# A change to a kernel

A Trainium2 kernel in raw Bass. Each change is traced through the code before it is run; then its result is given, and at the end why.

## The inputs

From the reference program:

~~~python
D_MODEL = 1024
BATCH = 1
SEQ = 1024
DEPTH = 1
RET_HEADS = 4
RET_DK = 128
RET_DV = 256
RET_CHUNK = 128
SWA_HEADS = 8
SWA_KV_HEADS = 2
SWA_DH = 64
WINDOW = 128
D_FF = 4 * D_MODEL
EPS = 1e-6
RET_QK = RET_HEADS * RET_DK
RET_V = RET_HEADS * RET_DV
SWA_Q = SWA_HEADS * SWA_DH
SWA_KV = SWA_KV_HEADS * SWA_DH
IN_SPLITS = (RET_QK, RET_QK, RET_V, RET_V, SWA_Q, SWA_KV, SWA_KV, D_MODEL, D_MODEL)
D_IN = sum(IN_SPLITS)
SPLIT_IDX = tuple(int(i) for i in np.cumsum(IN_SPLITS)[:-1])
MIX_WIDTH = D_MODEL
POOL_WIDTH = MIX_WIDTH // 2
POOL_WINDOWS = (2, 4, 8, 16)
N_POOL_GROUPS = len(POOL_WINDOWS)
POOL_GROUP_WIDTH = POOL_WIDTH // N_POOL_GROUPS
ATTN_WIDTH = MIX_WIDTH - POOL_WIDTH
HEAD_DIM = 64
N_HEADS = ATTN_WIDTH // HEAD_DIM
IN_WIDTH = POOL_WIDTH + 3 * ATTN_WIDTH + N_HEADS
D_FF_2 = 4 * D_MODEL
BLOCK_Q = 128
LN_EPS = 1e-5
NEG_INF = -1e30
ALPHA = float((2.0 * DEPTH) ** 0.25)
BETA = float((8.0 * DEPTH) ** -0.25)
_drawn_inputs = setup_inputs
def setup_inputs(seed=0):
    out = dict(first_inputs(seed))
    for name, value in second_inputs(seed + 1).items():
        if name != "x":
            out[name + "_2"] = value
    return out
def setup_inputs(seed=0):
    import zlib
    import numpy as np
    out = dict(_drawn_inputs(seed))
    spreads = {}
    factors = {'post_mix_norm': 3.557,
     'pre_mlp_norm': 4.133,
     'post_mlp_norm': 4.521,
     'b_f_2': 4.328,
     'pool_scale_2': 3.191,
     'ln2_b_2': 2.667}
    for name, (base, spread) in spreads.items():
        noise = np.random.default_rng([zlib.crc32(name.encode()), seed]).standard_normal(out[name].shape)
        drawn = base * np.exp(spread * noise) if base else spread * noise
        out[name] = __import__('jax').numpy.asarray(drawn.astype(out[name].dtype))
    for name, factor in factors.items():
        out[name] = (out[name] * factor).astype(out[name].dtype)
    return out
~~~

## The kernel

This version passes the check below. Parts that the changes do not touch are left out, as marked.

~~~python
from contextlib import ExitStack
import numpy as np
import concourse.bass as bass
from concourse import mybir
F32 = mybir.dt.float32
F32R = mybir.dt.float32r
BF16 = mybir.dt.bfloat16
ACT = mybir.ActivationFunctionType
ALU = mybir.AluOpType
T = 1024
D = 1024
NT = 8
ALPHA = float(2.0 ** 0.25)
EPS = 1e-6
LN_EPS = 1e-5
NEG = -1e30
# ... lines 17 to 23 stand in the diff
    c[:, 0:128] = np.eye(128)
    c[:, 128:256] = np.where(i[None, :] > i[:, None], NEG, 0.0)
    for h in range(4):
        lg = np.log(1.0 - 2.0 ** (-5.0 - h))
        diff = i[None, :] - i[:, None]
        c[:, 256 + 128 * h:384 + 128 * h] = np.where(diff >= 0, np.exp(lg * np.maximum(diff, 0)), 0.0) * 128 ** -0.5
        c[:, 768 + 128 * h:896 + 128 * h] = np.exp(lg * (i + 1.0))[None, :]
# ... lines 31 to 36 stand in the diff
        b[:, h, :] = np.where((dist >= 0) & (dist < 128), -(2.0 ** -(h + 1.0)) * dist, NEG)
    return c.astype(np.float32), b.reshape(128, 2048).astype(np.float32)
class Engine:
    def __init__(self, sem, e):
        self.sem, self.e, self.count, self.seen = sem, e, 0, {}
    def wait(self, *tokens):
        for t in tokens:
            if t is None:
                continue
            sem, value = t
            if self.seen.get(id(sem), 0) >= value:
                continue
            self.seen[id(sem)] = value
            if self.e is not None:
                self.e.wait_ge(sem, value)
    def do(self, f, *tokens):
        self.wait(*tokens)
        self.count += 1
        if self.e is not None:
            f(self.e).then_inc(self.sem, 1)
        return (self.sem, self.count)
    def run(self, f):
        if self.e is not None:
            f(self.e)
    def now(self):
# ... lines 62 to 71 stand in the diff
class Pipeline:
    def __init__(self, n, *stages):
        self.n, self.stages, self.step = n, stages, 0
    def push(self, *_):
        for lag in reversed(range(len(self.stages))):
            t = self.step - lag
            if 0 <= t < self.n:
                self.stages[lag](t)
        self.step += 1
        if self.step == self.n:
            for _ in range(len(self.stages) - 1):
                self.push()
def interleave(main, side, ratio):
    live = [main, side]
    credit = 0.0
    while live:
        if main in live:
            credit += 1.0
            try:
                next(main)
            except StopIteration:
                live.remove(main)
        else:
            credit += 1e9
        while side in live and credit >= ratio:
            credit -= ratio
            try:
                next(side)
            except StopIteration:
                live.remove(side)
            if main not in live:
                credit = 1e9
def build(nc, wp, x_in, rows, small, cst, swab, poolw, wf, out, sg, cd, yd):
    args = (wp, x_in, rows, small, cst, swab, poolw, wf, out, sg, cd, yd)
    with ExitStack() as ctx:
# ... lines 107 to 109 left out
        for reg, name in ((block.sync, "sp"), (block.scalar, "act"), (block.vector, "dve"), (block.gpsimd, "pool"),
                          (block.tensor, "pe")):
            @reg
            def _(e, name=name):
                said.append(program(nc, ctx, bank_t, made, sems, name, e, *args))
    assert all(d == said[0] for d in said)
    return said[0]
def program(nc, ctx, bank_t, made, sems, turn, engine, wp, x_in, rows, small, cst, swab, poolw, wf, out, sg, cd, yd):
    base = (nc.sbuf_base + 31) // 32 * 32
    def at(name, kb, shape, dt=F32):
        if name not in made:
            made[name] = nc.alloc_sbuf_tensor_at(name, shape, dt, offset=base + int(kb * 1024))
        return made[name]
# ... lines 123 to 126 left out
    banks = Banks(bank_t)
    pe, act, dve, pool, sp = (Engine(sem(f"s_{n}"), engine if n == turn else None) for n in ("pe", "act", "dve", "pool", "sp"))
    descs = []
    mark = {}
    XO, WO, RO, HO, CO, FO = 0, 32, 72, 84, 148, 149.625
    X = at("X", XO, [128, NT, D])
    whi = [at(f"whi{i}", WO + 4 * i, [128, 1024], F32R) for i in range(SLOTS)]
    wlo = [at(f"wlo{i}", WO + 20 + 4 * i, [128, 1024], F32R) for i in range(SLOTS)]
    raw = [at(f"raw{i}", RO + 4 * i, [128, 1024]) for i in range(RAWS)]
    ident = at("ident", CO, [128, 128])
    identb = at("identb", CO + 0.5, [128, 128], BF16)
    maskb = at("maskb", CO + 0.75, [128, 128], BF16)
    st = at("st", CO + 1, [128, 160])
    def H(name):
        return at(name + "hi", HO, [128, NT, T], F32R), at(name + "lo", HO + 32, [128, NT, T], F32R)
    def dma(dst, src, s, value, *tokens):
        sp.wait(*tokens)
        sp.run(lambda e: e.dma_start(dst, src).then_inc(s, 16))
        return (s, value)
    loads = {}
    def load(name, dst, src, *tokens):
        s = loads.setdefault(name, [sem("l_" + name), 0])
        s[1] += 16
# ... lines 150 to 160 stand in the diff
        a = act.do(lambda e: e.activation(whi[s][:, :], r[:, :], ACT.Copy), fetched[n], slot_free.get(n - SLOTS))
        b = dve.do(lambda e: e.tensor_tensor(out=wlo[s][:, :], in0=r[:, :], in1=whi[s][:, :].bitcast(F32),
                                             op=ALU.subtract), a)
        split_tok[n] = (a, b)
        fetch(n + RAWS)
    def ahead(limit):
        while W["split"] < min(limit, NPIECES):
            split(W["split"])
            W["split"] += 1
    def piece(*desc):
        n = W["cur"]
        W["cur"] += 1
        descs.append(desc)
        ahead(n + 1)
        pe.wait(*split_tok[n])
        return n
    def done(n, token):
        slot_free[n] = token
        ahead(n + SLOTS + 1)
    def hl(n):
        return whi[n % SLOTS], wlo[n % SLOTS]
    def mm3(out, sh, sl, mh, ml, first, last):
        pe.run(lambda e: e.matmul(out, sh, mh, start=first, stop=False))
        pe.run(lambda e: e.matmul(out, sh, ml, start=False, stop=False))
        f = lambda e: e.matmul(out, sl, mh, start=False, stop=last)
        if last:
            return pe.do(f)
        pe.run(f)
    def half_product(n, half, hi, lo, evac, *ready):
        wh, wl = hl(n)
        b, P, free = banks.take()
        pe.wait(free, *ready)
        for k in range(8):
            tok = mm3(P[:, :], wh[:, 128 * k:128 * k + 128], wl[:, 128 * k:128 * k + 128],
                      hi[:, k, 512 * half:512 * half + 512], lo[:, k, 512 * half:512 * half + 512], k == 0, k == 7)
            if k == 3:
                yield
        banks.give(b, evac(half, P, tok))
        if half == 1:
            done(n, tok)
        yield
    def feature_major(name, col, hi, lo, evac):
        n = piece("F", name, col)
        for half in range(2):
            yield from half_product(n, half, hi, lo, evac)
    def feature_major_start(name, cols, hi, lo, evacs, ready):
        ns = []
        for half in range(2):
            for c, evac in zip(cols, evacs):
                if half == 0:
                    ns.append(piece("F", name, c))
                run(half_product(ns[cols.index(c)], half, hi, lo, evac, *ready[4 * half + 3]))
    def token_major(name, col, hi, lo, evac):
        ns = [piece("T", name, col, 0), piece("T", name, col, 4)]
        for t in range(NT):
            b, P, free = banks.take()
            pe.wait(free)
# ... lines 218 to 222 left out
            banks.give(b, evac(t, P, tok))
            if t % 4 == 3:
# ... lines 225 to 227 left out
                yield
    def rows_group(name, ks, stat, acc, first, after=None, seed=None):
        mark["pre"] = pe.now()
        ns = [piece("D", name, k) for k in ks]
        for t in range(NT):
            for c in range(2):
                b, P, free = banks.take()
                pe.wait(free)
                for j, k in enumerate(ks):
# ... lines 237 to 241 left out
                if seed is not None:
                    add, ok = seed(t)
                    a = dve.do(lambda e: e.tensor_tensor(out=dst, in0=P[:, :], in1=add[:, 512 * c:512 * c + 512], op=ALU.add),
                               tok, ok, *first)
                elif first:
                    a = act.do(lambda e, dst=dst, P=P: e.activation(dst, P[:, :], ACT.Copy), tok)
                else:
                    a = dve.do(lambda e, dst=dst, P=P: e.tensor_tensor(out=dst, in0=P[:, :], in1=dst, op=ALU.add),
                               tok, act.now() if c == 0 and t == 0 else None, dve.now())
                banks.give(b, a)
# ... lines 252 to 256 left out
            if t % 2:
                yield
    def run(gen):
        for _ in gen:
            pass
    def transpose_split(src, t, hi, lo, tokens, free=()):
        for q in range(2):
            b, P, f = banks.take()
            pe.wait(f, *tokens)
            for j in range(4):
                k = 4 * q + j
                g = lambda e, j=j, k=k, P=P: e.transpose(P[:, 128 * j:128 * j + 128], src[:, 128 * k:128 * k + 128], ident[:, :])
# ... lines 269 to 329 left out
    for q in range(2):
        b, P, f = banks.take()
        pe.wait(f, vs_in)
# ... lines 333 to 358 left out
    def swa_scores(n):
        p = pt_[n % 2]
        j0 = 128 if n == 0 else 0
        last = None
        for mm in range(2):
            pair = [banks.take(), banks.take()]
            for m in range(2 * mm, 2 * mm + 2):
                for g in range(2):
                    b, P, f = pair[g]
                    pe.wait(f, qs_ok)
# ... lines 369 to 371 left out
            for g in range(2):
                b, P, f = pair[g]
                for m in range(2 * mm, 2 * mm + 2):
                    h = 4 * g + m
                    last = dve.do(lambda e: e.tensor_tensor_reduce(
# ... lines 377 to 380 left out
        nm = dve.do(lambda e: e.tensor_scalar(st[:, 32:40], st[:, 24:32], -1.0, None, ALU.mult), last, act.now())
        sk = dve.do(lambda e: e.tensor_tensor(out=st[:, 40:48], in0=st[:, 16:24], in1=st[:, 24:32], op=ALU.subtract), last)
        swa_nm[0] = sk
        for h in range(8):
            ex = act.do(lambda e, h=h: e.activation(p[:, h, j0:256], p[:, h, j0:256], ACT.Exp, bias=st[:, 32 + h:33 + h],
                                                    accum_out=st[:, 48 + h:49 + h]), nm, swa_nm[1])
# ... lines 387 to 395 left out
    def swa_values(n, ready):
        p = pt_[n % 2]
        jts = [1] if n == 0 else [0, 1]
        ob, O, of = banks.take()
        for g in range(2):
            for jt_ in jts:
                b, P, f = banks.take()
                pe.wait(f, ready)
# ... lines 404 to 410 left out
                pe.wait(a, of, vs_ok)
# ... lines 412 to 417 left out
    def swa_all():
        ready = swa_scores(0)
        yield
        for n in range(8):
            nxt = swa_scores(n + 1) if n < 7 else None
            yield
            swa_values(n, ready)
            ready = nxt
# ... lines 426 to 462 left out
    def retention(h):
# ... lines 464 to 470 left out
        for n in range(8):
            c = slice(128 * n, 128 * n + 128)
            b, P, f = banks.take()
            pe.wait(f, rready[h])
# ... lines 475 to 488 left out
            pe.wait(f, s1)
            o = pe.do(lambda e, P=P: e.matmul(P[:, 0:256], ss[n % 2][:, :], rv[i][:, n, :], start=True, stop=n == 0))
            if n > 0:
                pe.wait(q1, s_ok)
                o = pe.do(lambda e, P=P: e.matmul(P[:, 0:256], qtmp[n % 2][:, :], rs[(n - 1) % 2][:, :], start=False, stop=True))
            if n < 7:
                b2, P2, f2 = banks.take()
                pe.wait(f2, k1)
# ... lines 497 to 515 left out
        for m in range(2):
            for q in range(2):
                b, P, f = banks.take()
                pe.wait(f, d)
# ... lines 520 to 565 left out
    for m2 in range(4):
        n = piece("S", "w_swa_out", m2)
        wh, wl = hl(n)
        for mm in range(2):
            m = 2 * m2 + mm
            for half in range(2):
                c = slice(512 * half, 512 * half + 512)
                b, P, f = banks.take()
                pe.wait(f)
                for k in range(4):
                    pe.wait(sw_ok[k])
# ... lines 577 to 588 left out
    for m in range(8):
        n = piece("F", "w_ret_out", m)
        wh, wl = hl(n)
        for half in range(2):
            c = slice(512 * half, 512 * half + 512)
            b, P, f = banks.take()
            pe.wait(f)
            for k in range(8):
                pe.wait(rt_ok[k])
# ... lines 598 to 603 left out
            hi_ = mp[m // 2][:, m % 2, c]
# ... lines 605 to 611 left out
    acc = at("accX", XO, [128, NT, D])
# ... lines 613 to 617 left out
    row_ok = load("row", g1[:, :], rows[1].partition_broadcast(128), swa_dead, ret_dead, pool.now(), dve.now())
    row_ok = load("row", g2[:, :], rows[2].partition_broadcast(128))
    xs_free = [(pool.now(), dve.now())] * 3
    xl = {}
    def fetch_x(t):
        if t < NT:
            xl[t] = load(f"xl{t % 3}", xs[t % 3][:, :], x_in[128 * t:128 * t + 128, :], *xs_free[t % 3])
# ... lines 625 to 629 left out
    def m_square(t):
        r1[t] = act.do(lambda e: e.activation(hj[:, :], acc[:, t, :], ACT.Square, accum_out=st[:, 4 * t:4 * t + 1]),
                       accd[t], mg.get("j"), *z_dead)
        mg["j"] = r1[t]
    def m_residual(t):
        r = rstd(st[:, 4 * t:4 * t + 1], st[:, 4 * t + 1:4 * t + 2], 1.0 / D, EPS, r1[t])
        d = dve.do(lambda e: e.scalar_tensor_tensor(acc[:, t, :], acc[:, t, :], st[:, 4 * t + 1:4 * t + 2], g1[:, :],
                                                    ALU.mult, ALU.mult), r, row_ok)
        r1[t] = pool.do(lambda e: e.tensor_tensor(out=acc[:, t, :], in0=acc[:, t, :], in1=xs[t % 3][:, :], op=ALU.add), d, xl[t])
        xs_free[t % 3] = (r1[t],)
        fetch_x(t + 3)
    def m_square2(t):
        r2[t] = act.do(lambda e: e.activation(hj[:, :], acc[:, t, :], ACT.Square, accum_out=st[:, 4 * t + 2:4 * t + 3]), r1[t], mg["j"])
        mg["j"] = r2[t]
    def m_scale(t):
        r = rstd(st[:, 4 * t + 2:4 * t + 3], st[:, 4 * t + 3:4 * t + 4], 1.0 / D, EPS, r2[t])
        r2[t] = dve.do(lambda e: e.scalar_tensor_tensor(hs[t % 2][:, :], acc[:, t, :], st[:, 4 * t + 3:4 * t + 4], g2[:, :],
                                                        ALU.mult, ALU.mult), r, hs_free[t % 2])
    def m_transpose(t):
        hs_free[t % 2], h2_ok[t] = transpose_split(hs[t % 2], t, hhi2, hlo2, (r2[t],), (mg["x"],))
    mix = Pipeline(NT, m_square, m_residual, m_square2, m_scale, m_transpose)
# ... lines 651 to 653 left out
    for g in range(4):
        if g == 3:
            mg["x"] = pe.now()
        run(rows_group("w_out", [2 * g, 2 * g + 1], lambda k: (mp[k // 2][:, k % 2, :], mlo[:, k, :]), acc, g == 0,
                       mix_after if g == 3 else None))
    def mlp(up, down, hi, lo, ready, acc, first_copy, after, free, tag):
# ... lines 660 to 665 left out
        def up_evac(G, m):
            def evac(half, P, tok):
                i = count[0] % 2
                count[0] += 1
                c = slice(512 * half, 512 * half + 512)
                a = act.do(lambda e: e.activation(rr[i][:, :], P[:, :], ACT.Relu), tok, lastd[i], *free)
                p = pool.do(lambda e: e.tensor_tensor(out=uu[i][:, :], in0=rr[i][:, :], in1=rr[i][:, :], op=ALU.mult), a, lastd[i])
                b = act.do(lambda e: e.activation(uh[G % 2][:, m, c], rr[i][:, :], ACT.Square), a, u_free.get(G - 2))
                lastd[i] = dve.do(lambda e: e.tensor_tensor(out=ul[G % 2][:, m, c], in0=uu[i][:, :],
                                                            in1=uh[G % 2][:, m, c].bitcast(F32), op=ALU.subtract), p, b)
                return a
            return evac
        def up_group(G):
            for m in range(2):
                yield from feature_major(up, 2 * G + m, hi, lo, up_evac(G, m))
            u_ok[G] = dve.now()
        def down_group(G):
            pe.wait(u_ok[G])
            yield from rows_group(down, [2 * G, 2 * G + 1], lambda k: (uh[G % 2][:, k % 2, :], ul[G % 2][:, k % 2, :]), acc,
                                  first_copy and G == 0, after if G == 15 else None)
            u_free[G] = pe.now()
        feature_major_start(up, [0, 1, 2, 3], hi, lo, [up_evac(0, 0), up_evac(0, 1), up_evac(1, 0), up_evac(1, 1)], ready)
        u_ok[0] = u_ok[1] = dve.now()
        for G in range(16):
            if 0 < G < 15:
                run(up_group(G + 1))
            run(down_group(G))
    RR = 64
    acc2 = at("acc2", FO + 32, [128, NT, D])
# ... lines 695 to 697 left out
    ys, y_ok, yd_ok = {}, {}, {}
    def y_square(t):
        if t == 0:
            ys["dead"] = mark["pre"]
            ys["row"] = load("row", g3[:, :], rows[3].partition_broadcast(128), ys["dead"])
        ys["j"] = ys[t] = act.do(lambda e: e.activation(yj[:, :], acc2[:, t, :], ACT.Square, accum_out=st[:, 4 * t:4 * t + 1]),
                                 accd[t], ys["dead"], ys.get("j"))
    def y_residual(t):
        r = rstd(st[:, 4 * t:4 * t + 1], st[:, 4 * t + 1:4 * t + 2], 1.0 / D, EPS, ys[t])
        d = dve.do(lambda e: e.scalar_tensor_tensor(acc2[:, t, :], acc2[:, t, :], st[:, 4 * t + 1:4 * t + 2], g3[:, :],
                                                    ALU.mult, ALU.mult), r, ys["row"])
        ys[t] = pool.do(lambda e: e.tensor_tensor(out=acc[:, t, :], in0=acc[:, t, :], in1=acc2[:, t, :], op=ALU.add), d)
    def y_transpose(t):
        r, y_ok[t] = transpose_split(acc[:, t, :], t, yhi, ylo, (ys[t],), (ys["dead"],))
        a = act.do(lambda e: e.activation(acc[:, t, :], acc[:, t, :], ACT.Copy, scale=ALPHA), r)
        yd_ok[t] = load("yd", yd[t], acc[:, t, :], a)
    mlp1_norm = Pipeline(NT, y_square, y_residual, y_transpose)
    def mlp1_after(t, tok):
        accd[t] = tok
        mlp1_norm.push()
    free1 = (pe.now(), act.now(), dve.now(), pool.now())
# ... lines 719 to 726 stand in the diff
    pr = at("pr", FO + 58, [128, 64])
    pd = at("pd", XO, [128, 4, T])
    cc = at("cc", FO + 64, [8, T])
    ce = at("ce", FO + 68, [8, T])
    wfr = at("wfr", FO + 72, [128, 64])
    wfh = at("wfh", FO + 72.25, [128, 64], F32R)
# ... lines 733 to 739 stand in the diff
    ps_ok = load("ps", st[:, 152:156], small["pool_scale"])
# ... lines 741 to 746 stand in the diff
    mask_ok = dve.do(lambda e: e.tensor_copy(identb[:, :], ident[:, :]), a)
    a = act.do(lambda e: e.activation(wfh[:, :], wfr[:, :], ACT.Copy), wf_ok)
    wfs = dve.do(lambda e: e.tensor_tensor(out=wfl[:, :], in0=wfr[:, :], in1=wfh[:, :].bitcast(F32), op=ALU.subtract), a)
    for half in range(2):
        c = slice(512 * half, 512 * half + 512)
        b, P, f = banks.take()
        pe.wait(f, wfs)
        for k in range(8):
            tok = mm3(P[0:8, :], wfh[:, 8 * k:8 * k + 8], wfl[:, 8 * k:8 * k + 8], yhi[:, k, c], ylo[:, k, c], k == 0, k == 7)
        a = act.do(lambda e: e.activation(cc[:, c], P[0:8, :], ACT.Identity, bias=st[0:8, 159:160]), tok, bf_ok, *freeF)
        banks.give(b, a)
    a1 = act.do(lambda e: e.activation(ce[:, :], cc[:, :], ACT.Abs), a)
    a2 = act.do(lambda e: e.activation(ce[:, :], ce[:, :], ACT.Exp, scale=-1.0), a1)
    a2 = act.do(lambda e: e.activation(ce[:, :], ce[:, :], ACT.Ln, bias=1.0), a2)
    d = dve.do(lambda e: e.tensor_scalar(cc[:, :], cc[:, :], 0.0, None, ALU.min), a1)
    d = dve.do(lambda e: e.tensor_tensor(out=ce[:, :], in0=cc[:, :], in1=ce[:, :], op=ALU.subtract), d, a2)
    d = dve.do(lambda e: e.memset(cc[:, :], 1.0), d)
    c_sum = dve.do(lambda e: e.tensor_tensor_scan(cc[:, :], cc[:, :], ce[:, :], 0.0, ALU.mult, ALU.add), d)
    d = dve.do(lambda e: e.tensor_scalar(ce[:, :], cc[:, :], -1.0, None, ALU.mult), c_sum)
    c_st = load("cst_", cd, ce[:, :], d)
    def pool_differences():
        tok = None
        for g, win in enumerate((2, 4, 8, 16)):
            src, width, i = u2[:, g, :], 1, 0
            while width < win:
                dst = (pA, pB)[i % 2]
                a = dve.do(lambda e: e.tensor_tensor(out=dst[:, width:], in0=src[:, width:], in1=src[:, :T - width], op=ALU.add),
                           tok, u_in)
                tok = dve.do(lambda e: e.tensor_copy(dst[:, 0:width], src[:, 0:width]), tok)
                tok = (tok[0], max(tok[1], a[1]))
                src, width, i = dst, 2 * width, i + 1
                yield
            a = dve.do(lambda e: e.tensor_tensor(out=src[:, 0:16], in0=src[:, 0:16], in1=pr[:, 16 * g:16 * g + 16], op=ALU.mult), tok, pr_ok)
            a = dve.do(lambda e: e.tensor_tensor(out=pd[:, g, 0:16], in0=src[:, 0:16], in1=u2[:, g, 0:16], op=ALU.subtract), a, yd_ok[7])
            tok = dve.do(lambda e: e.scalar_tensor_tensor(pd[:, g, 16:], src[:, 16:], 1.0 / win, u2[:, g, 16:], ALU.mult, ALU.subtract))
            yield
    def qk_products():
        for m in range(4):
            yield from feature_major("q_2", m, yhi, ylo, scaled_to(q2[:, m, :], 0.125, *freeF))
            if m == 0:
                b, P, f = banks.take()
                pe.wait(f, c_sum)
                for t in range(NT):
                    tok = pe.do(lambda e: e.transpose(P[:, 8 * t:8 * t + 8], cc[:, 128 * t:128 * t + 128], ident[0:8, 0:8]))
                banks.give(b, dve.do(lambda e: e.tensor_copy(cT[:, :], P[:, 0:64]), tok))
                qk_["cT"] = dve.now()
            yield from feature_major("k_2", m, yhi, ylo, scaled_to(k2[:, m, :], 1.0, *freeF))
    qk_ = {}
# ... lines 795 to 818 stand in the diff
            c = slice(512 * half, 512 * half + 512)
            b, P, f = banks.take()
            pe.wait(f, pd_ok, pw_ok)
            tok = pe.do(lambda e: e.matmul(P[:, :], pw[:, g, :], pd[:, g, c], start=True, stop=True))
            s = st[:, 152 + g:153 + g]
            h_ = act.do(lambda e: e.activation(chi[g][:, c], P[:, :], ACT.Copy, scale=s), tok, ps_ok, y_dead)
            l_ = dve.do(lambda e: e.scalar_tensor_tensor(clo[g][:, c], P[:, :], s, chi[g][:, c].bitcast(F32),
# ... lines 826 to 952 stand in the diff
            yr_ok[t] = load(f"yr{t % 3}", yr[t % 3][:, :], yd[t], yd_ok[7], *yr_free[t % 3])
    def seed(t):
        if t not in seeded:
            seeded.add(t)
            if t > 0:
                yr_free[(t - 1) % 3] = (dve.now(),)
                fetch_y(t + 2)
        return yr[t % 3], yr_ok[t]
    seeded = set()
    for t in range(3):
        fetch_y(t)
    row_ok = load("row", lg[:, :], rows[4].partition_broadcast(128), *a_dead)
    row_ok = load("row", lb[:, :], rows[5].partition_broadcast(128))
    lns, z_ok, lx_free, z2_ok = {}, {}, [(), (), ()], {}
    def l_stats(t):
        d = accd[t]
        for c in range(2):
            d = dve.do(lambda e: e.bn_stats(st[:, 12 * t + 6 * c:12 * t + 6 * c + 6], acc[:, t, 512 * c:512 * c + 512]), d, dve.now())
        d = dve.do(lambda e: e.bn_aggr(st[:, 96 + 4 * t:98 + 4 * t], st[:, 12 * t:12 * t + 12]), d)
        v = st[:, 97 + 4 * t:98 + 4 * t]
        d = dve.do(lambda e: e.tensor_scalar(v, v, 1.0, LN_EPS, ALU.mult, ALU.add), d)
        lns[t] = act.do(lambda e: e.activation(v, v, ACT.Sqrt), d)
    def l_scale(t, dst, gain, row, *tokens):
        m, v = st[:, 96 + 4 * t:97 + 4 * t], st[:, 97 + 4 * t:98 + 4 * t]
        r = dve.do(lambda e: e.reciprocal(v, v), lns[t])
        d = dve.do(lambda e: e.tensor_scalar(dst, acc[:, t, :], m, v, ALU.subtract, ALU.mult), r, *tokens)
        lns[t] = pool.do(lambda e: e.tensor_tensor(out=dst, in0=dst, in1=gain[:, :], op=ALU.mult), d, row)
    def l_bias(t, dst, bias, row):
        lns[t] = dve.do(lambda e: e.tensor_tensor(out=dst, in0=dst, in1=bias[:, :], op=ALU.add), lns[t], row)
    def l_transpose(t):
        r, z_ok[t] = transpose_split(lx[t % 3], t, zhi, zlo, (lns[t],), (lnx[0],))
        z2_ok[t] = act.do(lambda e: e.activation(acc[:, t, :], lx[t % 3][:, :], ACT.Copy, scale=ALPHA), lns[t])
        lx_free[t % 3] = (r, z2_ok[t])
    lnx = [None]
    ln1 = Pipeline(NT, l_stats, lambda t: l_scale(t, lx[t % 3][:, :], lg, row_ok, *lx_free[t % 3]),
# ... lines 988 to 991 left out
    for g in range(4):
        pe.wait(cat_ok[2 * g], cat_ok[2 * g + 1])
        lnx[0] = pe.now()
        run(rows_group("w_out_2", [2 * g, 2 * g + 1], lambda k: (chi[k], clo[k]), acc, a_dead, ln1_after if g == 3 else None,
                       seed if g == 0 else None) if g == 0 else
            rows_group("w_out_2", [2 * g, 2 * g + 1], lambda k: (chi[k], clo[k]), acc, False, ln1_after if g == 3 else None))
    fg = at("fg", FO + 32, [128, D])
    fb = at("fb", FO + 36, [128, D])
    frow = load("row", fg[:, :], rows[6].partition_broadcast(128), dve.now(), pool.now(), act.now(), pe.now())
    frow = load("row", fb[:, :], rows[7].partition_broadcast(128))
    outs = []
    def o_out(t):
        outs.append(load("out", out[128 * t:128 * t + 128, :], acc[:, t, :], lns[t]))
    ln2 = Pipeline(NT, l_stats, lambda t: l_scale(t, acc[:, t, :], fg, frow), lambda t: l_bias(t, acc[:, t, :], fb, frow), o_out)
# ... lines 1006 to 1010 left out
    sp.wait(outs[-1])
    assert W["cur"] == NPIECES, W["cur"]
    return descs
def pack(inputs, descs):
# ... lines 1015 to 1023 left out
    for i, name in enumerate(("u_2", "q_2", "k_2", "v_2")):
# ... lines 1025 to 1029 left out
    for n, d in enumerate(descs):
# ... lines 1031 to 1040 left out
def kernel(**inputs):
    import concourse.bacc as _bacc
    from concourse.bass_utils import run_bass_kernel_spmd as _run
    inputs = {k: np.asarray(v) for k, v in inputs.items()}
    nc = _bacc.Bacc("TRN2", target_bir_lowering=False, num_devices=1, dynamic_dma_scratch_size=1024)
    cst, swab = constants()
    arrays = {
# ... lines 1048 to 1050 left out
        "cst_d": cst,
# ... lines 1052 to 1058 left out
    I = {n: nc.dram_tensor(n, a.shape, F32, kind="ExternalInput").ap() for n, a in arrays.items()}
    I["wp_d"] = nc.dram_tensor("wp_d", (NPIECES, 128, 1024), F32, kind="ExternalInput").ap()
    out = nc.dram_tensor("out_d", (T, D), F32, kind="ExternalOutput").ap()
    sg = nc.dram_tensor("sg_d", (16, 128, T), F32, kind="Internal").ap()
    cd = nc.dram_tensor("cd_d", (8, T), F32, kind="Internal").ap()
    yd = nc.dram_tensor("yd_d", (NT, 128, D), F32, kind="Internal").ap()
# ... lines 1065 to 1069 left out
~~~

## The check

Each version is built for the chip and then run in the instruction-level simulator with its race detector on. The run must end, and the outputs must be finite and agree with the reference within bounds. A version can fail by a data race, a semaphore race, a deadlock, NaN or inf, wrong values, a read of memory that it has not written, or a refusal by the build. The simulator fills memory that was never written with NaN and refuses most reads of bytes that still belong to an earlier tile.

## Change 1, to the kernel above

~~~diff
--- before.py
+++ after.py
@@ -17,7 +17,7 @@
 NPIECES = 218
 SLOTS = 5
 RAWS = 3
-CW = 128 + 128 + 512 + 512 + 4 + 64
+CW = 128 + 128 + 512 + 512 + 4 + 64 + 256
 def constants():
     c = np.zeros((128, CW), np.float64)
     i = np.arange(128)
@@ -31,6 +31,8 @@
         c[:, 1280 + h] = np.exp(lg * (127.0 - i)) * 128 ** -0.5
     for g, win in enumerate((2, 4, 8, 16)):
         c[:, 1284 + 16 * g:1300 + 16 * g] = 1.0 / np.minimum(np.arange(16) + 1.0, win)
+    for j in range(2):
+        c[2 * j:2 * j + 2, 1348 + 128 * j:1476 + 128 * j] = 1.0
     b = np.zeros((128, 8, 256), np.float64)
     dist = (i[:, None] + 128) - np.arange(256)[None, :]
     for h in range(8):
@@ -62,10 +64,13 @@
         return (self.sem, self.count) if self.count else None
 class Banks:
     def __init__(self, tensors):
-        self.t, self.at, self.freed = tensors, 0, [None] * len(tensors)
+        self.t, self.freed = tensors, [None] * len(tensors)
+        self.turn(range(len(tensors)))
+    def turn(self, order):
+        self.order, self.at = list(order), 0
     def take(self):
-        b = self.at
-        self.at = (self.at + 1) % len(self.t)
+        b = self.order[self.at]
+        self.at = (self.at + 1) % len(self.order)
         return b, self.t[b], self.freed[b]
     def give(self, b, token):
         self.freed[b] = token
@@ -150,11 +155,12 @@
         return dma(dst, src, s[0], s[1], *tokens)
     raw_sem = [sem(f"raw_{i}") for i in range(RAWS)]
     fetched, split_tok, slot_free = {}, {}, {}
-    W = {"cur": 0, "split": 0}
-    def fetch(n):
-        if n >= NPIECES:
+    W = {"cur": 0, "split": 0, "limit": NPIECES, "late": []}
+    def fetch(n, *tokens):
+        if n >= W["limit"]:
+            W["late"] += [n] if n < NPIECES else []
             return
-        tokens = split_tok[n - RAWS] if n >= RAWS else ()
+        tokens += split_tok[n - RAWS] if n >= RAWS else ()
         fetched[n] = dma(raw[n % RAWS][:, :], wp[n], raw_sem[n % RAWS], 16 * (n // RAWS + 1), *tokens)
     def split(n):
         r, s = raw[n % RAWS], n % SLOTS
@@ -719,8 +725,9 @@
     mlp("w_up", "w_down", hhi2, hlo2, h2_ok, acc2, True, mlp1_after, free1, "a")
     q2 = at("q2", FO, [128, 4, T])
     k2 = at("k2", FO + 16, [128, 4, T])
-    vhi = at("vhi", FO + 32, [128, NT, 512], F32R)
-    vlo = at("vlo", FO + 48, [128, NT, 512], F32R)
+    vhi = [at("vhi", FO + 32, [128, NT, 768], F32R)[:, s, :] for s in range(NT)]
+    vlo = [at("vlo", FO + 56, [128, 5, 768], F32R)[:, s, :] for s in range(5)] + \
+          [at("vlo5", XO + 16, [128, 3, 768], F32R)[:, s, :] for s in range(3)]
     u2 = at("u2", FO + 32, [128, 4, T])
     pA = at("pA", FO + 48, [128, T])
     pB = at("pB", FO + 52, [128, T])
@@ -733,7 +740,8 @@
     wfl = at("wfl", FO + 72.5, [128, 64], F32R)
     cT = at("cT", FO + 72.75, [128, 64])
     rm = at("rmask", FO + 59, [128, 128])
-    pw = at("pw", XO + 16, [128, 4, 128])
+    pw = at("pw", XO + 29, [128, 4, 128])
+    selr = at("selr", XO + 27, [4, 256])
     freeF = (pe.now(), act.now(), dve.now(), pool.now())
     wf_ok = load("wf", wfr[:, :], wf, *freeF)
     bf_ok = load("bf", st[0:8, 159:160], small["b_f"])
@@ -741,6 +749,7 @@
     mk_ok = load("mask", rm[:, :], cst[:, 128:256])
     pr_ok = load("pr", pr[:, :], cst[:, 1284:1348])
     pw_ok = load("pw", pw[:, :, :], poolw, yd_ok[7])
+    sel_in = load("sel", selr[:, :], cst[0:4, 1348:1604], yd_ok[7])
     feature_major_start("u_2", [0, 1, 2, 3], yhi, ylo, [scaled_to(u2[:, m, :], 1.0, *freeF) for m in range(4)], y_ok)
     u_in = act.now()
     a = dve.do(lambda e: e.tensor_copy(maskb[:, :], rm[:, :]), mk_ok)
@@ -795,24 +804,44 @@
     interleave(qk_products(), pool_differences(), 1.5)
     cT_ok = qk_["cT"]
     qk_ok, pd_ok = act.now(), dve.now()
-    QS = [at(f"QS{i}", XO + 4 * i, [128, T], F32R) for i in range(2)]
-    KH = [at(f"KH{i}", XO + 8 + 4 * i, [128, T], F32R) for i in range(2)]
-    KL = [at(f"KL{i}", XO + 16 + 4 * i, [128, T], F32R) for i in range(2)]
-    nb = [at(f"nb{i}", XO + 24 + 4 * i, [128, T]) for i in range(2)]
+    QS = [[at(f"QS{p}{j}", (HO + 32, XO)[p] + 4 * j, [128, T], F32R) for j in range(2)] for p in range(2)]
+    KH = [[at(f"KH{p}{j}", (HO + 40, XO + 8)[p] + 4 * j, [128, T], F32R) for j in range(2)] for p in range(2)]
+    KL = [at(f"KL{t}", FO + 16 + 4 * t, [128, T], F32R) for t in range(4)]
+    stack_ok = {}
+    def stack(t, *tokens):
+        for j in range(2):
+            own, other = slice(64 * j, 64 * j + 64), slice(64 - 64 * j, 128 - 64 * j)
+            q, k = q2[own, t, :], k2[own, t, :]
+            a = act.do(lambda e: e.activation(QS[t % 2][j][own, :], q, ACT.Copy), qk_ok, *tokens)
+            act.do(lambda e: e.activation(KH[t % 2][j][own, :], k, ACT.Copy))
+            b_ = act.do(lambda e: e.activation(KH[t % 2][j][other, :], k, ACT.Copy))
+            pool.do(lambda e: e.tensor_tensor(out=QS[t % 2][j][other, :], in0=q, in1=QS[t % 2][j][own, :].bitcast(F32),
+                                              op=ALU.subtract), a, pool.now())
+            pool.do(lambda e: e.tensor_tensor(out=KL[t][own, :], in0=k, in1=KH[t % 2][j][own, :].bitcast(F32), op=ALU.subtract),
+                    b_, pool.now())
+        stack_ok[t] = (b_, pool.now())
+    selm = at("selm", XO + 31, [4, 256], F32R)
+    sel_ok = act.do(lambda e: e.activation(selm[:, :], selr[:, :], ACT.Copy), sel_in)
+    for V, value in ((vhi, 1.0), (vlo, 0.0)):
+        for s in range(NT):
+            v = V[s].rearrange("p (a c) -> p a c", a=4)[:, :, 64:128]
+            pool.do(lambda e: e.memset(v.bitcast(F32), value), pd_ok, mask_ok, c_st, cT_ok, yd_ok[7])
+    ends_ok = pool.now()
+    W["limit"] = W["cur"] + 4 + SLOTS
     for vh in range(2):
         def ev(t, P, tok):
-            hi_, lo_ = vhi[:, t, 256 * vh:256 * vh + 256], vlo[:, t, 256 * vh:256 * vh + 256]
-            a = act.do(lambda e: e.activation(hi_, P[:, 0:256], ACT.Copy), tok, pd_ok, mask_ok)
-            return dve.do(lambda e: e.tensor_tensor(out=lo_, in0=P[:, 0:256], in1=hi_.bitcast(F32), op=ALU.subtract), a)
+            hi_, lo_ = (V[t].rearrange("p (a b c) -> p a b c", a=4, b=3)[:, 2 * vh:2 * vh + 2, 0:3:2, :] for V in (vhi, vlo))
+            src = P[:, 0:256].rearrange("p (a b c) -> p a b c", a=2, b=2)
+            a = act.do(lambda e: e.activation(hi_, src, ACT.Copy), tok, pd_ok, mask_ok)
+            return dve.do(lambda e: e.tensor_tensor(out=lo_, in0=src, in1=hi_.bitcast(F32), op=ALU.subtract), a, c_st, cT_ok)
         run(token_major("v_2", 256 * vh, yhi, ylo, ev))
-    v_ok = dve.now()
+    v_ok = (dve.now(), ends_ok)
+    raw_dead = (act.now(), dve.now())
     y_dead = pe.now()
-    chi = [at(f"chi{k}", HO + 4 * k, [128, T], F32R) for k in range(4)] + \
-          [at("chi4", HO + 32, [128, T], F32R), at("chi5", HO + 40, [128, T], F32R),
-           at("chi6", FO, [128, T], F32R), at("chi7", FO + 8, [128, T], F32R)]
-    clo = [at(f"clo{k}", HO + 16 + 4 * k, [128, T], F32R) for k in range(4)] + \
-          [at("clo4", HO + 36, [128, T], F32R), at("clo5", HO + 44, [128, T], F32R),
-           at("clo6", FO + 4, [128, T], F32R), at("clo7", FO + 16, [128, T], F32R)]
+    stack(0, y_dead)
+    chi = [at(f"chi{k}", kb, [128, T], F32R) for k, kb in enumerate((HO, HO + 4, HO + 8, HO + 12, FO, FO + 8, FO + 12, FO + 24))]
+    clo = [at(f"clo{k}", kb, [128, T], F32R)
+           for k, kb in enumerate((HO + 16, HO + 20, HO + 24, HO + 28, FO + 4, FO + 16, FO + 20, HO + 60))]
     cat_ok = {}
     for g in range(4):
         for half in range(2):
@@ -826,127 +855,153 @@
                                                          ALU.mult, ALU.subtract), h_)
             banks.give(b, l_)
         cat_ok[g] = l_
-    pd_dead = pe.now()
-    sx = [[at(f"sx{i}{j}", HO + 48 + 8 * i + 4 * j, [128, T]) for j in range(2)] for i in range(2)]
-    PH = [at(f"PH{i}", FO + 64 + 2 * i, [128, 512], F32R) for i in range(2)]
-    PL = [at(f"PL{i}", FO + 68 + 2 * i, [128, 512], F32R) for i in range(2)]
-    s_free, p_free2, fa = [None] * 2, [(pd_dead, c_st, cT_ok)] * 2, {"n": 0}
-    items = [(t, i) for t in range(4) for i in range(8)]
-    nb_ok, stack_ok = {}, {}
+    pd_dead = pw_dead = pe.now()
+    P_ = [at(f"P{i}", HO + 56 + 2 * i, [128, 512]) for i in range(2)]
+    rl = at("rl", XO + 29, [128, 512])
+    PH = [at(f"PH{i}", RO + 2 * i, [128, 512], F32R) for i in range(3)]
+    PL = [at(f"PL{i}", RO + 6 + 2 * i, [128, 512], F32R) for i in range(3)]
+    nb = [at("nb0", HO + 48, [128, T]), at("nb1", XO + 25, [128, T])]
+    nmr = [at(f"nmr{i}", HO + 52 + 2 * i, [4, 512], F32R) for i in range(2)]
+    nh = at("nh", FO + 72, [128, 8], F32R)
+    n4 = at("n4", FO + 72.0625, [128, 16])
+    nct = at("nct", FO + 72.25, [128, 64])
+    nct_ok = dve.do(lambda e: e.tensor_scalar(nct[:, :], cT[:, :], -1.0, None, ALU.mult), cT_ok, wfs)
+    items = [(t, Q) for t in range(4) for Q in range(2)]
+    nb_ok, nmr_ok, item_done, fa = {}, {}, {}, {}
     def fetch_nb(t, *tokens):
         for j in range(2):
             nb_ok[2 * t + j] = load(f"nb{j}", nb[j][:, :], cd[2 * t + j].partition_broadcast(128), c_st, *tokens)
-    def stack(t, *tokens):
-        for j in range(2):
+    def maxima(idx):
+        t, Q = items[idx]
+        p, mx = t % 2, st[:, 32 * (idx % 2):32 * (idx % 2) + 16]
+        for ii in range(4):
+            i = 4 * Q + ii
+            for j in range(2):
+                own = slice(64 * j, 64 * j + 64)
+                for ch in range(Q + 1):
+                    w = 512 if ch < Q else 128 * ii + 128
+                    qc, kc = slice(128 * i, 128 * i + 128), slice(512 * ch, 512 * ch + w)
+                    b, P, f = banks.take()
+                    pe.wait(f, *stack_ok[t])
+                    pe.run(lambda e: e.matmul(P[:, 0:w], QS[p][j][:, qc], KH[p][j][:, kc], start=True, stop=False))
+                    g = lambda e: e.matmul(P[:, 0:w], QS[p][j][own, qc], KL[t][own, kc], start=False, stop=ch < Q)
+                    if ch == Q:
+                        pe.wait(mask_ok)
+                        pe.run(g)
+                        tok = pe.do(lambda e: e.matmul(P[:, w - 128:w], identb[:, :], maskb[:, :], start=False, stop=True))
+                    else:
+                        tok = pe.do(g)
+                    mo = mx[:, 8 * ch + 2 * ii + j:8 * ch + 2 * ii + j + 1]
+                    d = dve.do(lambda e: e.tensor_tensor_reduce(out=P[:, 0:w], in0=P[:, 0:w], in1=nb[j][:, kc], scale=1.0, scalar=NEG,
+                                                                op0=ALU.add, op1=ALU.max, accum_out=mo), tok, nb_ok[2 * t + j])
+                    banks.give(b, d)
+                yield
+        m = mx[:, 8 * Q:8 * Q + 8]
+        if Q:
+            d = dve.do(lambda e: e.tensor_tensor(out=m, in0=m, in1=mx[:, 0:8], op=ALU.max), d)
+            if t < 3:
+                fetch_nb(t + 1, d)
+        m3 = m.rearrange("p (i j) -> p i j", j=2)
+        cq = cT[:, 32 * Q:32 * Q + 32].rearrange("p (i h) -> p i h", h=8)[:, :, 2 * t:2 * t + 2]
+        d = dve.do(lambda e: e.tensor_tensor(out=m3, in0=m3, in1=cq, op=ALU.add), d, cT_ok)
+        d = dve.do(lambda e: e.tensor_tensor(out=m3, in0=cq, in1=m3, op=ALU.subtract), d)
+        h_ = dve.do(lambda e: e.tensor_copy(nh[:, :], m), d)
+        n3 = n4[:, :].rearrange("p (a two) -> p a two", two=2)
+        dve.do(lambda e: e.tensor_copy(n3[:, :, 0], nh[:, :].bitcast(F32)), h_, fa.get("n4"))
+        d = dve.do(lambda e: e.tensor_tensor(out=n3[:, :, 1], in0=m, in1=nh[:, :].bitcast(F32), op=ALU.subtract))
+        yield
+        b, P, f = banks.take()
+        pe.wait(f, d)
+        for ii in range(4):
+            tok = pe.do(lambda e: e.transpose(P[0:4, 128 * ii:128 * ii + 128], n4[:, 4 * ii:4 * ii + 4], ident[:, :]))
+        fa["n4"] = tok
+        nmr_ok[idx] = act.do(lambda e: e.activation(nmr[idx % 2][:, :], P[0:4, :], ACT.Copy), tok, item_done.get(idx - 2), y_dead)
+        banks.give(b, nmr_ok[idx])
+    P_free, PHL_free, rl_free = [()] * 2, [raw_dead] * 3, [None, None]
+    def weights(n, idx, j, k):
+        t, Q = items[idx]
+        p, own = t % 2, slice(64 * j, 64 * j + 64)
+        q0 = max(512 * Q, 128 * k)
+        w = 512 * Q + 512 - q0
+        kc = slice(128 * k, 128 * k + 128)
+        diag = q0 == 128 * k
+        b, P, f = banks.take()
+        pe.wait(f, nmr_ok[idx], sel_ok, *stack_ok[t])
+        pe.run(lambda e: e.matmul(P[:, 0:w], selm[:, 128 * j:128 * j + 128], nmr[idx % 2][:, 512 - w:512], start=True, stop=False))
+        pe.run(lambda e: e.matmul(P[:, 0:w], KH[p][j][:, kc], QS[p][j][:, q0:q0 + w], start=False, stop=False))
+        g = lambda e: e.matmul(P[:, 0:w], KL[t][own, kc], QS[p][j][own, q0:q0 + w], start=False, stop=not diag)
+        if diag:
+            pe.run(g)
+            tok = pe.do(lambda e: e.matmul(P[:, 0:128], maskb[:, :], identb[:, :], start=False, stop=True))
+        else:
+            tok = pe.do(g)
+        bias = nct[:, 8 * k + 2 * t + j:8 * k + 2 * t + j + 1]
+        h_ = act.do(lambda e: e.activation(PH[n % 3][:, 0:w], P[:, 0:w], ACT.Exp, bias=bias), tok, nct_ok, y_dead, *PHL_free[n % 3])
+        a = act.do(lambda e: e.activation(P_[n % 2][:, 0:w], P[:, 0:w], ACT.Exp, bias=bias), *P_free[n % 2])
+        banks.give(b, a)
+        d = dve.do(lambda e: e.tensor_tensor(out=PL[n % 3][:, 0:w], in0=P_[n % 2][:, 0:w], in1=PH[n % 3][:, 0:w].bitcast(F32),
+                                             op=ALU.subtract), a)
+        P_free[n % 2] = (d,)
+        return w, (h_, a, d)
+    def values(n, idx, j, k, made_):
+        t, Q = items[idx]
+        w, ok = made_
+        vc = slice(192 * t + 64 * j, 192 * t + 64 * j + 128)
+        last = k == 4 * Q + 3
+        ob = 6 + j
+        O = banks.t[ob]
+        if k == 0:
+            pe.wait(banks.freed[ob])
+        pe.wait(*v_ok, *ok)
+        for V, W_, a, z in ((vhi, PH, k == 0, False), (vlo, PH, False, False), (vhi, PL, False, last)):
+            tok = pe.do(lambda e: e.matmul(O[:, 512 - w:512], V[k][:, vc], W_[n % 3][:, 0:w], start=a, stop=z))
+        PHL_free[n % 3] = (tok,)
+        if last:
             own, other = slice(64 * j, 64 * j + 64), slice(64 - 64 * j, 128 - 64 * j)
-            q, k = q2[own, t, :], k2[own, t, :]
-            a = act.do(lambda e: e.activation(QS[j][own, :], q, ACT.Copy), qk_ok, *tokens)
-            b_ = act.do(lambda e: e.activation(KH[j][own, :], k, ACT.Copy))
-            act.do(lambda e: e.activation(KH[j][other, :], k, ACT.Copy))
-            dve.do(lambda e: e.tensor_tensor(out=QS[j][other, :], in0=q, in1=QS[j][own, :].bitcast(F32), op=ALU.subtract), a)
-            dve.do(lambda e: e.tensor_tensor(out=KL[j][own, :], in0=k, in1=KH[j][own, :].bitcast(F32), op=ALU.subtract), b_)
-            dve.do(lambda e: e.tensor_tensor(out=KL[j][other, :], in0=k, in1=KH[j][own, :].bitcast(F32), op=ALU.subtract))
-            stack_ok[2 * t + j] = (act.now(), dve.now())
-    def scores(idx):
-        t, i = items[idx]
-        nk = 128 * (i + 1)
-        done_ = []
-        for j in range(2):
-            s = sx[idx % 2][j]
-            col = 8 * (idx % 2) + 4 * j
-            nm, ls, prev = st[:, col + 2:col + 3], st[:, col + 3:col + 4], NEG
-            for c0 in range(0, nk, 512):
-                w = min(512, nk - c0)
-                diag = c0 + w == nk
-                b, P, f = banks.take()
-                pe.wait(f, *stack_ok[2 * t + j])
-                pe.run(lambda e: e.matmul(P[:, 0:w], QS[j][:, 128 * i:128 * i + 128], KH[j][:, c0:c0 + w], start=True, stop=False))
-                g = lambda e: e.matmul(P[:, 0:w], QS[j][:, 128 * i:128 * i + 128], KL[j][:, c0:c0 + w], start=False, stop=not diag)
-                if diag:
-                    pe.wait(mask_ok)
-                    pe.run(g)
-                    tok = pe.do(lambda e: e.matmul(P[:, w - 128:w], identb[:, :], maskb[:, :], start=False, stop=True))
-                else:
-                    tok = pe.do(g)
-                mo = st[:, col + c0 // 512:col + c0 // 512 + 1]
-                last = dve.do(lambda e: e.tensor_tensor_reduce(
-                    out=s[:, c0:c0 + w], in0=P[:, 0:w], in1=nb[j][:, c0:c0 + w], scale=1.0, scalar=prev, op0=ALU.add,
-                    op1=ALU.max, accum_out=mo), tok, nb_ok[2 * t + j], s_free[idx % 2], last_max(), y_dead)
-                fa["max"] = last
-                banks.give(b, last)
-                prev = mo
-            cq = cT[:, 8 * i + 2 * t + j:8 * i + 2 * t + j + 1]
-            d = dve.do(lambda e: e.scalar_tensor_tensor(nm, prev, cq, cq, ALU.add, ALU.subtract, reverse1=True), last, cT_ok)
-            a = act.do(lambda e: e.activation(s[:, 0:nk], s[:, 0:nk], ACT.Exp, bias=nm, accum_out=ls), d)
-            done_.append((s, ls, a))
-        if i == 7 and t < 3:
-            fetch_nb(t + 1, last)
-            stack(t + 1, pe.now())
-        return [normalise(s, ls, nk, a) for s, ls, a in done_]
-    def last_max():
-        return fa.get("max")
-    def normalise(s, ls, nk, a):
-        r = dve.do(lambda e: e.reciprocal(ls, ls), a)
-        return dve.do(lambda e: e.tensor_scalar(s[:, 0:nk], s[:, 0:nk], ls, None, ALU.mult), r)
-    def transposed(idx, q, ready):
-        t, i = items[idx]
-        b, P, f = banks.take()
-        pe.wait(f, *ready)
-        ks_ = range(2 * q, min(2 * q + 2, i + 1))
-        for k in ks_:
-            for j in range(2):
-                c = 256 * (k - 2 * q) + 128 * j
-                tok = pe.do(lambda e: e.transpose(P[:, c:c + 128], sx[idx % 2][j][:, 128 * k:128 * k + 128], ident[:, :]))
-        s_free[idx % 2] = tok
-        p = fa["n"] % 2
-        fa["n"] += 1
-        w = 256 * len(ks_)
-        a = act.do(lambda e: e.activation(PH[p][:, 0:w], P[:, 0:w], ACT.Copy), tok, *p_free2[p])
-        d = dve.do(lambda e: e.tensor_tensor(out=PL[p][:, 0:w], in0=P[:, 0:w], in1=PH[p][:, 0:w].bitcast(F32), op=ALU.subtract), a)
-        banks.give(b, d)
-        return ks_, p, (a, d)
-    def weighted(idx, O, part):
-        t, i = items[idx]
-        ks_, p, ok = part
-        pe.wait(*ok)
-        for k in ks_:
-            c = 256 * (k - ks_[0])
-            v = slice(128 * t, 128 * t + 128)
-            args = [(vhi, PH, k == 0, False), (vhi, PL, False, False), (vlo, PH, False, k == i)]
-            for V, Q, first, last in args:
-                tok = pe.do(lambda e: e.matmul(O[:, 0:256], V[:, k, v], Q[p][:, c:c + 256], start=first, stop=last))
-        p_free2[p] = (tok,)
-        return tok
-    fetch_nb(0, yd_ok[7])
-    stack(0, pd_dead)
-    pe.wait(v_ok)
-    ready = scores(0)
-    for idx in range(32):
-        t, i = items[idx]
-        later = scores(idx + 1) if idx < 31 else None
-        ob, O, of = banks.take()
-        n = (i + 2) // 2
-        part = transposed(idx, 0, ready)
-        pe.wait(of)
-        for q in range(n):
-            nxt = transposed(idx, q + 1, ready) if q + 1 < n else None
-            tok = weighted(idx, O, part)
-            part = nxt
-        for j in range(2):
-            r = slice(64 * j, 64 * j + 64)
-            hi_, lo_ = chi[4 + t][r, 128 * i:128 * i + 128], clo[4 + t][r, 128 * i:128 * i + 128]
-            src = O[r, 128 * j:128 * j + 128]
-            a = act.do(lambda e: e.activation(hi_, src, ACT.Copy), tok, y_dead, dve.now())
-            last = dve.do(lambda e: e.tensor_tensor(out=lo_, in0=src, in1=hi_.bitcast(F32), op=ALU.subtract), a)
-        banks.give(ob, last)
-        cat_ok[4 + t] = last
-        ready = later
+            hi_, lo_ = chi[4 + t][own, 512 * Q:512 * Q + 512], clo[4 + t][own, 512 * Q:512 * Q + 512]
+            d = dve.do(lambda e: e.reciprocal(rl[own, :], O[other, :]), tok, rl_free[j], pw_dead)
+            d = dve.do(lambda e: e.tensor_tensor(out=rl[own, :], in0=O[own, :], in1=rl[own, :], op=ALU.mult), d)
+            banks.give(ob, d)
+            a = act.do(lambda e: e.activation(hi_, rl[own, :], ACT.Copy), d, y_dead, *stack_ok[min(t + 1, 3)])
+            rl_free[j] = pool.do(lambda e: e.tensor_tensor(out=lo_, in0=rl[own, :], in1=hi_.bitcast(F32), op=ALU.subtract),
+                                 a, pool.now())
+            cat_ok[4 + t] = rl_free[j]
+            if j:
+                item_done[idx] = tok
+    steps = [(idx, j, k) for idx, (t, Q) in enumerate(items) for j in range(2) for k in range(4 * Q + 4)]
+    banks.turn(range(6))
+    fetch_nb(0, y_dead, sel_ok)
+    run(maxima(0))
+    LAG = 2
+    made_ = {}
+    side, credit = iter(()), 0.0
+    for n in range(len(steps) + LAG):
+        if n < len(steps):
+            idx, j, k = steps[n]
+            t, Q = items[idx]
+            if j == 0 and k == 0:
+                run(side)
+                side = maxima(idx + 1) if idx < 7 else iter(())
+                per = 10.0 / (8 * Q + 8 - 1)
+            made_[n] = weights(n, idx, j, k)
+            if Q == 0 and j == 0 and k == 3 and t < 3:
+                stack(t + 1, item_done.get(idx - 1, pd_dead), pd_dead)
+            credit += per
+            while credit >= 1:
+                credit -= 1
+                next(side, None)
+        if n >= LAG:
+            values(n - LAG, *steps[n - LAG], made_.pop(n - LAG))
+    banks.turn(range(8))
+    W["limit"] = NPIECES
+    for n in W["late"]:
+        fetch(n, pe.now())
     zhi, zlo = H("z")
     lg = at("lg", FO + 32, [128, D])
     lb = at("lb", FO + 36, [128, D])
     lx = [at(f"lx{i}", FO + 40 + 4 * i, [128, D]) for i in range(3)]
     yr = [at(f"yr{i}", FO + 52 + 4 * i, [128, D]) for i in range(3)]
-    a_dead = (pe.now(), act.now(), dve.now())
+    a_dead = (pe.now(), act.now(), dve.now(), pool.now())
     yr_free, yr_ok = [a_dead] * 3, {}
     def fetch_y(t):
         if t < NT:
~~~

### Trace

1. The diff in order.
   - CW grows by 256 and `constants` adds selector rows.
   - `Banks` gains `turn`.
   - `fetch` gains a limit and a late list.
   - `vhi`/`vlo` become 768 wide, with `vlo5` in XO. `pw` moves and `selr` is added with its load.
   - QS/KH are doubled, KL has four tiles, and the subtracts of `stack` move to the Pool engine. `selm` and the 64-column end memsets are added. `ev` is strided and `raw_dead` is new.
   - chi/clo move.
   - `scores`, `transposed` and `weighted` give way to `maxima`, `weights` and `values`. New tiles are P_, rl, nmr, nh, n4 and nct; PH, PL and nb move.
   - `a_dead` gains the Pool token.

2. Selector. Columns 1348..1603 fit CW = 1348+256. Rows 2j and 2j+1 are 1 in block j. `n4` column 4ii+2j+two is transposed to row 2j+two, so `selm[:, 128j:...]` adds the high and low parts for head j. This agrees.

3. Map of XO in KiB: QS1/KH1 0–16 (over pd), vlo5 16–25 (3·3072 B = 9 KiB), nb1 25–29 (over selr 27–28), rl 29–31 (over pw), selm 31–32.
   - Is nb1 loaded over a live selr? `fetch_nb(0, y_dead, sel_ok)` closes it.
   - rl waits `pw_dead`, and stack(1) gets `pd_dead`.
   - The old acc bytes are covered by `yd_ok[7]`, which sp waited before `sel_in`, DVE waited before pd, and Pool waits in the memsets.

4. Map of FO: vhi 32–56 and vlo 56–71 (5·3072 B = 15 KiB). vlo lies over pr, rm, cc and ce. The memsets wait `pd_ok, mask_ok, c_st, cT_ok, yd_ok[7]`; DVE writes wait `a, c_st, cT_ok`. `mask_ok` follows the DVE read of rm, and `cT_ok` follows the PE read of cc. nh (32 B at 72), n4 (64 B at 72.0625) and nct (72.25) replace wfr/wfh. PE's wfh reads precede the scan and the transposes behind `cT_ok`, so nct is ordered.

5. V layout. `192t+64j .. +128` gives (V, ones) for j=0 and (ones, V) for j=1. Values therefore land in rows `own` and sums in `other`. The `0:3:2` slice of `ev` fills blocks 0 and 2, four 64-column runs against a source viewed as 2×2×64. vlo's middle is 0. Pool writes the middles, and PE waits `*v_ok`, which holds `ends_ok`.

6. Could a DMA land in raw while PH/PL use RO 0–12? Let c be `cur` before v_2. The last earlier `done(c-1)` splits to c+4 and fetches to c+7. The limit is c+9. `done(c+3)` splits to c+8, whose fetch exists, and c+9..c+11 go to the late list. All three raws have then been read, and `raw_dead` holds both readers' tokens. Late fetches wait `pe.now()`. PE had waited for DVE's reads of PH through `ok`, so the restart is ordered.

7. `stack`. KL[t] has exactly k2[:,t]'s bytes. Is k overwritten before ACT copies it? Pool's subtract waits `b_`, the later of ACT's two k reads, and it is elementwise in place over the same 64 rows. KL's other half belongs to the other j and is written from its own k half. QS own = q high, other = q low; KH has k high in both halves; KL × QS adds on `own` only. The product is right. Operands are in SBUF, as Pool needs. Adjacent Pool instructions carry `pool.now()`, which meets the Trainium skill's warning in its GPSIMD page that consecutive Pool instructions do not order the Q7 cores.

8. Reuse of QS/KH. stack(2) is issued at idx 2, k=3 (local step 3). Values of idx 1 finished in emission at local step 1, so `item_done[1]` exists and covers PE's t=0 reads. stack(3) uses `item_done[3]` likewise. stack(1) falls back to `pd_dead`.

9. chi/clo: chi4/clo4 = q2[0], q2[1]; chi5/clo5 = q2[2], KL0; chi6/clo6 = q2[3], KL1; chi7 = KL2; clo7 = HO+60. For t=0 the writer needs q2[1] consumed, and `*stack_ok[min(t+1,3)]` gives it, set at n=3 before the first final values at n=5. KL0 at t=1 was last read by PE before the awaited `tok`. In HO, QS0/KH0 use 32–48, nb0 48–52, nmr 52–56, P_ 56–60 and clo7 60–64, all disjoint and behind `y_dead`.

10. Does zlo[:,7,:], also HO+60, destroy clo7 during the last w_out_2 group? Tile t writes columns 128t..128t+127, after transposes that depend on `accd[t]`, itself after that group's product for t. The matching columns of clo7 have been consumed if the left-out stationary slice is by t, as the layout of token rows demands. It closes by alignment.

11. `maxima`. Q=0, ii=0: w=128, mask at 0:128, column j. Q=1, ii=3: chunk 0 w=512 column 6+j, chunk 1 w=512 column 14+j. `m` merges both. The result cq-(m+cq) is about -m. The DVE reduce has one PSUM and one SBUF input and writes F32. nb is refetched only after the merge that follows every reader. In `n3`, the copy waits for the prior transpose token.

12. `weights`. Q=1, k=0: q0=512, w=512, unmasked. k=4: diagonal. k=7: q0=896, w=128, nmr 384:512. `maskb` as stationary yields the [k,q] transpose. The bias is -c_k from nct. exp(S-c_k-m) is bounded near 1, so no overflow appears, and the term of the key that gives the maximum keeps each sum positive.

13. `values` starts k=0 at full 512 columns, later k add on the right part, and the last is w=128. Banks 6 and 7 are outside `turn(range(6))`. Their reuse waits `banks.freed[ob]`, DVE's final read. PH slot n%3: values(n) is emitted at step n+2, before weights(n+3), so the token is the right one. P_ waits the DVE read two steps earlier.

14. Could nmr be overwritten early because `item_done.get(idx-2)` is still None? The generator ends on its tenth `next`: local step about 6–7 with per 10/7, about 14 with 10/15. The needed token appears at local step 1. Only idx 0 and 1 get None legitimately.

15. Deadlock: every token is taken from an instruction emitted earlier, so the order is acyclic. cat_ok[4+t] is Pool's last token, behind ACT's chi write. `a_dead` adds Pool, which read rl in acc's bytes.

16. Is `v.bitcast(F32)` memset legal as an operand later read as F32R? Values 1.0 and 0.0 are exact in either form. The Trainium skill does not say whether a builder objects, and this is the residual doubt, with tile names in left-out lines a smaller one.

17. Forecast: no fault follows from the printed lines. The riskiest new access is the PH/PL use of the raw buffers, closed by `W["limit"] = W["cur"] + 4 + SLOTS` with `raw_dead` and `fetch(n, pe.now())`. A pass is expected.

Verdict before the run: it passes the check (chance of passing: 80 in 100).

### Result

The version passed the check.

## Why change 1 passed

A near version failed with a data race:

~~~text
RaceCondition: Single-core race (core 0)
WRITE(accX_427) without proper synchronization with prior op READ(rl_805) which is Pool instruction #196, but this WRITE is only synchronized with Pool instructions through #195.
Prior Instruction I-8875 :  PL TensorTensor wait:S[s_pool]>=190 out=[dt.float32r@clo7_802_set+512:[[1024, 64], [1, 512]]] in=[dt.float32@rl_805_set:[[512, 64], [1, 512]], dt.float32@chi7_794_set+512:[[1024, 64], [1, 512]]] op=AluOpType.subtract  update:S[s_pool]++1
[cut]
~~~

From that version to this one:

~~~diff
--- before.py
+++ after.py
@@ -1002,5 +1002,5 @@
     lx = [at(f"lx{i}", FO + 40 + 4 * i, [128, D]) for i in range(3)]
     yr = [at(f"yr{i}", FO + 52 + 4 * i, [128, D]) for i in range(3)]
-    a_dead = (pe.now(), act.now(), dve.now())
+    a_dead = (pe.now(), act.now(), dve.now(), pool.now())
     yr_free, yr_ok = [a_dead] * 3, {}
     def fetch_y(t):
~~~

The change puts `rl` at `XO + 29`, occupying 29–31 KiB. Tile 7 of `acc` is 28–32 KiB of the same region. The last reader of `rl` is now a Pool subtract in `values`, writing `lo_` from `rl[own, :]`. Before the change there was no `rl`: DVE computed that residual straight from PSUM, and the replaced attention code issued no Pool instruction, so `a_dead` needed no Pool token.

In group 0 of `w_out_2`, the DVE adds into `acc` wait `*first`, which is `a_dead`. PE waits `cat_ok[6]` and `cat_ok[7]`, the Pool tokens of t=2 and t=3, only at g=3, so they do not protect the first writes. DVE's own waits through `rl_free` do not reach the subtracts of the last item either. The last `reciprocal`, for j=1, waits `rl_free[1]`, the token of the item before, and no later `reciprocal` waits the new `rl_free[0]` or `rl_free[1]`. The added `pool.now()` reaches both.

The near version lacks only that token. Its message names the race: a write of `accX` against Pool's read of `rl`, in the subtract writing `clo7` over the first 64 partitions from column 512, which is t=3, Q=1, j=0. The writer's instruction is not in the printed part of the message; it is likely the group 0 add at t=7. The deciding rule comes from the code and the message: reused bytes whose last reader is on another engine need a wait that covers that reader, and that reader is now on an engine that `a_dead` did not include.

The trace in hindsight. The forecast was right. Step 15 decided it with "`a_dead` adds Pool, which read rl in acc's bytes", but in one clause, without tracing that `cat_ok[7]` is waited only at g=3. Step 17 named the PH/PL use of the raw buffers as the riskiest access; the near version shows that `rl` under `acc` also hung on one token. Step 10 rested on the left-out stationary slice in `rows_group`. The pass settles that the build accepts the bitcast memset of step 16, and that the simulator reported no race over `zlo` and `clo7` in step 10. How the chip behaves is not run.

To carry over. When a change puts the last read of a scratch region on another engine, check that the token set guarding the next owner of those bytes includes that engine, and that no relied-on wait comes only in a later group.
